# A change to a kernel

A Trainium2 kernel in raw Bass. Each change is traced through the code before it is run; then its result is given, and at the end why.

## The inputs

From the reference program:

~~~python
D_MODEL = 1024
BATCH = 1
SEQ = 256
DEPTH = 2
GRID_W = 64
CTX_LEN = 256
LN_EPS = 1e-5
D_CONV = 512
CONV_WIDTH = 31
N_Q_HEADS = 8
N_KV_HEADS = 2
HEAD_DIM = 64
WINDOW = 128
BLOCK = 128
ROPE_BASE = 10000.0
D_ATTN = N_Q_HEADS * HEAD_DIM
D_KV = N_KV_HEADS * HEAD_DIM
N_MLSTM_HEADS = 4
MLSTM_HEAD_DIM = 128
D_MLSTM = N_MLSTM_HEADS * MLSTM_HEAD_DIM
CHUNK = 64
N_GATE_COLS = 2 * 2 * N_MLSTM_HEADS
N_BRANCHES = 3
IN_SPLITS = (2 * D_CONV, D_ATTN, D_KV, D_KV, D_MLSTM, D_MLSTM, D_MLSTM, D_MLSTM, N_GATE_COLS, N_BRANCHES * D_MODEL)
D_IN = 2 * D_CONV + D_ATTN + 2 * D_KV + 4 * D_MLSTM + N_GATE_COLS + N_BRANCHES * D_MODEL
N_EXPERTS = 16
N_GROUPS = 4
EXPERTS_PER_GROUP = N_EXPERTS // N_GROUPS
TOP_K = 2
D_EXPERT = 512
kernel_name = "hybrid_conv_swa_mlstm_moe_dit"
_drawn_inputs = setup_inputs
def setup_inputs(seed: int = 0) -> dict:
    key = jax.random.key(seed)
    ks = iter(jax.random.split(key, 40))
    f32 = jnp.float32
    def nrm(shape, scale):
        return jax.random.normal(next(ks), shape, f32) * scale
    D = D_MODEL
    beta = (8.0 * DEPTH) ** -0.25
    f_bias = jnp.linspace(3.0, 6.0, N_MLSTM_HEADS, dtype=f32)
    ig_b = nrm((DEPTH, 2, N_MLSTM_HEADS), 0.1)
    fg_b = f_bias + nrm((DEPTH, 2, N_MLSTM_HEADS), 0.1)
    return {
        "x": nrm((BATCH, SEQ, D), 1.0),
        "c": nrm((BATCH, D), 1.0),
        "ctx": nrm((BATCH, CTX_LEN, D), 1.0),
        "c_ctx": nrm((D,), 1.0),
        "ln_in_g": 1.0 + nrm((D,), 0.02),
        "ln_in_b": nrm((D,), 0.02),
        "w_router": nrm((D, N_EXPERTS), D ** -0.5),
        "b_router": nrm((N_EXPERTS,), 0.01),
        "w_mod": nrm((DEPTH, D, 6 * D), D ** -0.5),
        "b_mod": nrm((DEPTH, 6 * D), 0.02),
        "w_in": nrm((DEPTH, D, D_IN), D ** -0.5),
        "conv_w": nrm((DEPTH, CONV_WIDTH, D_CONV), CONV_WIDTH ** -0.5),
        "conv_b": nrm((DEPTH, D_CONV), 0.02),
        "conv_ln_g": 1.0 + nrm((DEPTH, D_CONV), 0.02),
        "conv_ln_b": nrm((DEPTH, D_CONV), 0.02),
        "w_a_out": nrm((DEPTH, D_CONV, D), D_CONV ** -0.5),
        "attn_sink": nrm((DEPTH, N_Q_HEADS), 0.5),
        "w_b_out": nrm((DEPTH, D_ATTN, D), D_ATTN ** -0.5),
        "mlstm_gate_b": jnp.stack([ig_b, fg_b], axis=2),
        "mlstm_norm_g": 1.0 + nrm((DEPTH, D_MLSTM), 0.02),
        "w_c_out": nrm((DEPTH, D_MLSTM, D), D_MLSTM ** -0.5),
        "w_out": nrm((DEPTH, D, D), beta * D ** -0.5),
        "ln1_g": 1.0 + nrm((DEPTH, D), 0.02),
        "ln1_b": nrm((DEPTH, D), 0.02),
        "moe_w_gu": nrm((DEPTH, N_EXPERTS, D, 2 * D_EXPERT), D ** -0.5),
        "moe_w_dn": nrm((DEPTH, N_EXPERTS, D_EXPERT, D), beta * D_EXPERT ** -0.5),
        "ln2_g": 1.0 + nrm((DEPTH, D), 0.02),
        "ln2_b": nrm((DEPTH, D), 0.02),
    }
def setup_inputs(seed=0):
    import zlib
    import numpy as np
    out = dict(_drawn_inputs(seed))
    spreads = {}
    factors = {'conv_b': 6.042,
     'conv_ln_g': 7.382,
     'conv_ln_b': 8.0,
     'attn_sink': 22.82,
     'mlstm_norm_g': 7.351}
    for name, (base, spread) in spreads.items():
        noise = np.random.default_rng([zlib.crc32(name.encode()), seed]).standard_normal(out[name].shape)
        drawn = base * np.exp(spread * noise) if base else spread * noise
        out[name] = __import__('jax').numpy.asarray(drawn.astype(out[name].dtype))
    for name, factor in factors.items():
        out[name] = (out[name] * factor).astype(out[name].dtype)
    return out
~~~

## The kernel

This version passes the check below. Parts that the changes do not touch are left out, as marked.

~~~python
from contextlib import ExitStack
import numpy as np
import concourse.bass as bass
from concourse import mybir
F32 = mybir.dt.float32
ALU = mybir.AluOpType
ACT = mybir.ActivationFunctionType
AX_X = mybir.AxisListType.X
P = 128
D = 1024
KD = D // P
DEPTH = 2
S_LAT, S_CTX = 256, 256
T = S_LAT + S_CTX
TT = T // P
D_CONV, TAPS = 512, 31
PAD = TAPS // 2
CT = D_CONV // P
# ... lines 19 to 21 left out
NE, NG, EPG, DE, TOP_K = 16, 4, 4, 512, 2
# ... lines 23 to 26 left out
K_SCALE = MH ** -0.5
# ... lines 28 to 30 left out
BANKS = 8
ROTATED = 7
MOD_BANK = 7
CAP = P // 4
QUAD = P // CAP
NX = KD + FT
MAX_BLOCKS = 48
# ... lines 38 to 41 left out
SH1, SC1, G1, SH2, SC2, G2 = 0, 8, 16, 24, 32, 40
N_MOD = 6 * KD
# ... lines 44 to 113 left out
def psum_order():
    order = [("c",), ("prep",)]
    order += [("tr1", 0, 0, k) for k in range(KD // 2)]
    order += [("tr1", 0, 1, k) for k in range(2)] + [("modt", 0)]
    for l in range(DEPTH):
        nt = token_tiles(l)
# ... lines 120 to 155 left out
        for h in range(nt // 2):
            order += [("tr2", l, h, k) for k in range(KD // 2)]
            order += [("nat", l, 0, c) for c in range(2)] if h else []
# ... lines 159 to 168 stand in the diff
        if b is None:
            b, turn = turn % ROTATED, turn + 1
        place[key] = (b, uses[b])
        uses[b] += 1
    return order, place
# ... lines 174 to 180 stand in the diff
    rows = [np.stack([token + 1, 2 * token + c + 1, 0 * token], 2).reshape(P, 3 * TT) for c in range(2)]
    return np.concatenate([blocks_from, places, *rows, p // CAP - QUAD, block_row], 1).astype(np.float32)
def host_constants():
    nf = DH // 4
    inv = ROPE_BASE ** (-np.arange(nf, dtype=np.float32) / np.float32(nf))
    pos = np.arange(S_LAT)
    row, col = pos // GRID_W, pos % GRID_W
    d = np.arange(P) % DH
    ang = np.where((d < DH // 2)[:, None], row[None, :], col[None, :]).astype(np.float32) * inv[d % nf][:, None]
    second = (d % (2 * nf)) >= nf
    cos, sin = np.cos(ang), np.where(second[:, None], np.sin(ang), -np.sin(ang))
    partner = np.arange(P) + np.where(second, -nf, nf)
    perm = np.zeros((P, P), np.float32)
# ... lines 194 to 209 left out
def build(nc, a, out):
    order, place = psum_order()
    with ExitStack() as ctx:
        def sb(name, shape):
            return ctx.enter_context(nc.sbuf_tensor(name, shape, F32))
        H = sb("H", [P, TT, D])
# ... lines 216 to 218 left out
        upad = sb("upad", [P, CT, 2, S_LAT + 2 * PAD])
        convT = sb("convT", [P, CT, T])
        qkT = sb("qkT", [P, 6, T])
        v_tok = sb("v_tok", [P, TT, NKV * DH])
        mqk = sb("mqk", [P, 8, T])
# ... lines 224 to 228 left out
        ident = sb("ident", [P, P])
        perm = sb("perm", [P, P])
        before = sb("before", [P, P])
# ... lines 232 to 279 left out
        y_row = ctx.enter_context(nc.sbuf_tensor("y_row", [P, MAX_BLOCKS], mybir.dt.uint32))
        expert_id = ctx.enter_context(nc.sbuf_tensor("expert_id", [1, MAX_BLOCKS], mybir.dt.int32))
        blocks_to = ctx.enter_context(nc.sbuf_tensor("blocks_to", [1, NE], mybir.dt.int32))
        n_blocks = [blocks(l) for l in range(DEPTH)]
        n_quads = [block_quads(l) for l in range(DEPTH)]
        us = nc.dram_tensor("us", [T, D], F32).ap()
        ys = nc.dram_tensor("ys", [T * TOP_K * QUAD, D // QUAD], F32).ap()
# ... lines 287 to 297 left out
        y_tok = [buf.rearrange("p a b -> p (a b)")[:, u * 2 * D:(u + 1) * 2 * D] for buf in (arena[:, :, :], yab[:, :, :])
# ... lines 299 to 308 left out
        o += 2 * TT * (MAX_BLOCKS + 1)
        in_block = routing[:, o:o + 2 * TT * MAX_BLOCKS].rearrange("p (c t b) -> p c t b", c=2, t=TT)
        o += 2 * TT * MAX_BLOCKS
# ... lines 312 to 317 left out
        table = routing[:, o:o + 3 * MAX_BLOCKS]
        o += 3 * MAX_BLOCKS
        no_row = routing[:, o:o + MAX_BLOCKS]
        o += MAX_BLOCKS
# ... lines 322 to 338 stand in the diff
        hT_blk = v_tok[:, 0:2, :]
        staging = [buf[:, 2 * x:2 * x + 2, :].rearrange("p a b -> p (a b)") for buf in (yab, uT, arena) for x in range(4)]
        ln_rows = mo_tok[:, :, :, :].rearrange("p a b c -> p (a b c)")
        ln_g, ln_b = ln_rows[:, 0:D], ln_rows[:, D:2 * D]
        def ln_rows_of(w):
            return (ln_g, ln_b) if w % 2 == 0 else g_rows
        g_rows = [qkT[:, 4:6, :].rearrange("p a b -> p (a b)"),
                  upad[:, :, :, :].rearrange("p a b c -> p (a b c)")[:, 0:D]]
        tri_buf = upad[:, :, :, :].rearrange("p a b c -> p (a b c)")[:, 0:2 * TT * P]\
            .rearrange("p (u s t) -> p u s t", u=2, s=TT)
        r_cover = convT[0:1, 0:2, :].rearrange("p a b -> p (a b)")[:, 0:MAX_BLOCKS * NE].rearrange("p (b e) -> p b e", e=NE)
        mod_rows = upad[:, :, :, :].rearrange("p a b c -> p (a b c)")[:, 2 * TT * P:2 * TT * P + 512]
        router_rows = upad[:, :, :, :].rearrange("p a b c -> p (a b c)")[:, 2 * TT * P:2 * TT * P + T]
# ... lines 352 to 355 left out
        psum = [ctx.enter_context(nc.psum_tensor(f"psum{b}", [P, 512], F32)) for b in range(BANKS)]
        def sem(name):
            return ctx.enter_context(nc.semaphore(name))
# ... lines 359 to 366 left out
        rows_used = sem("ln_rows_used")
# ... lines 368 to 386 left out
        G_BANK, D_BANK, H_BANK, X_BANK = (0, 1), (2, 3), (4, 5), (6, 7)
        quads_ready = [sem(f"quad_transposes_ready{i}") for i in range(2)]
        quads_drained = [sem(f"quad_transposes_drained{i}") for i in range(2)]
        up_drained = sem("block_up_drained")
        silu_ready = sem("block_silu_ready")
        hidT_ready, hidT_drained = sem("block_hidden_transposed"), sem("block_hidden_drained")
        down_drained = sem("block_down_drained")
# ... lines 394 to 398 left out
        us_stored = [sem(f"token_rows_stored{t}") for t in range(TT)]
        route_row_loaded, routed = sem("routing_constants_loaded"), sem("slot_rows_ready")
# ... lines 401 to 406 stand in the diff
            return psum[place[key][0]]
        def wait_ready(eng, *key):
# ... lines 409 to 412 left out
        def wait_drained(eng, *key):
            eng.wait_ge(drained[place[key][0]], place[key][1] + 1)
        def ready_of(*key):
            return ready[place[key][0]]
        def drained_of(*key):
# ... lines 418 to 423 stand in the diff
            return sum((n + 1 - u) // 2 for n in n_blocks[:l])
        win = [a["w_in"][l].rearrange("(k p) n -> p k n", p=P) for l in range(DEPTH)]
# ... lines 426 to 522 left out
        def _(sp):
            def load(key):
# ... lines 525 to 527 left out
                if kind == "mod":
                    u, half = key[2:]
# ... lines 530 to 539 left out
                elif kind == "kk":
# ... lines 541 to 543 left out
                    for dst, src in copies[2:4]:
                        sp.dma_start(dst, src).then_inc(k_copy_loaded, 16)
# ... lines 546 to 560 left out
                for dst, src in pairs:
                    sp.dma_start(dst, src).then_inc(loaded[s], 16)
            def load_when_free(key):
                n = index[key]
                if key == ("a", 1, 0):
                    for t in range(2):
                        sp.wait_ge(gathered[t], 16)
# ... lines 568 to 579 left out
            def load_expert(l):
                parts = expert_parts(l)
                for x in range(NX):
# ... lines 583 to 585 left out
                    sp.dma_start(ring[:, n % NS, (x % 2) * D:(x % 2 + 1) * D], parts[x][0]).then_inc(w_loaded[x], 16)
                nt = token_tiles(l)
                for e in range(1, NE):
                    for x in range(4 if e == 1 else 0, NX):
# ... lines 590 to 593 left out
                        elif x == 8:
                            sp.wait_ge(quads_ready[1], quad_base[l] + 1)
# ... lines 596 to 598 left out
            for dst, src in first_small:
                sp.dma_start(dst, src).then_inc(c_rows_loaded, 16)
# ... lines 601 to 613 left out
            for t in range(2):
                sp.wait_ge(h_ready, sum(NORM_TILES) - 1 + t)
                sp.dma_start(out[0, t * P:(t + 1) * P, :], H[:, t, :]).then_inc(out_sent, 16)
# ... lines 617 to 622 left out
        def _(pool):
            def load_norm_rows(w):
                pool.wait_ge(rows_used, w)
# ... lines 626 to 628 left out
            def dispatch_and_collect(l):
                nt, nb, nquad = token_tiles(l), n_blocks[l], n_quads[l]
# ... lines 631 to 637 left out
                def gather_quad(p):
                    if p >= 3:
                        pool.wait_ge(quads_ready[1], quad_base[l] + p - 1)
                    pool.indirect_dma_start(x_blk[:, p % 2, :], None, us, bass.IndirectOffsetOnAxis(x_row[:, p:p + 1], 0),
                                            bounds_check=T - 1, oob_is_err=False)\
                        .then_inc(quad_loaded[p % 2], 16)
                pool.wait_ge(routed, 2 * l + 1)
# ... lines 645 to 655 stand in the diff
                    if b >= 2:
                        pool.wait_ge(hidT_ready, base + b - 1)
                    nc.gpsimd.tensor_tensor(hid_blk[:, u, :], gated_blk[:, u, :], silu_blk[:, u, :], ALU.mult)\
                        .then_inc(up_drained, 1)
                hidden(0)
                for b in range(nb):
                    if b + 1 < nb:
# ... lines 663 to 675 stand in the diff
                               a[name].rearrange("b (t p) d -> p (b t) d", p=P)).then_inc(x_loaded[tile], 16)
            wait_ready(pool, "gate", 0, 0)
# ... lines 678 to 680 left out
            for dst, src in setup:
                pool.dma_start(dst, src).then_inc(setup_loaded, 16)
            for l in range(DEPTH):
# ... lines 684 to 693 left out
                pool.dma_start(route_row, a["k_route"]).then_inc(route_row_loaded, 16)
# ... lines 695 to 705 left out
        def _(pe):
            def mm(dst, lhsT, rhs, start=True, stop=True):
                return nc.tensor.matmul(dst, lhsT, rhs, start=start, stop=stop)
# ... lines 709 to 726 left out
            for l in range(DEPTH):
                nt = token_tiles(l)
                n = nt * P
                def modulation(x):
                    if x is None:
                        return
                    m, u, half = x
# ... lines 734 to 751 left out
                def transposes(which, h, first=0, last_k=KD // 2):
                    pe.wait_ge(h_ready, 2 * (norm_halves(2 * l + which) + h + 1))
# ... lines 754 to 817 left out
                for c in range(4):
                    wait_slot(pe, "mqk", l, c)
# ... lines 820 to 896 left out
                wait_bank(pe, "cols", l)
                for i in range(8):
                    src = grow[0:64, 5 if i < 4 else 6, (i % 4) * P:(i % 4 + 1) * P]
                    last = nc.tensor.transpose(bank("cols", l)[:, i * 64:(i + 1) * 64], src, ident[0:64, 0:64])
                done(last, "cols", l)
                for t in range(8):
                    wait_drained(pe, "mqk", l, t)
# ... lines 904 to 906 left out
                for i in range(len(UNITS) + 2):
# ... lines 908 to 913 left out
                    if 0 <= i - 2 < len(UNITS):
# ... lines 915 to 917 left out
                        for half in range(nt // 2):
                            wait_bank(pe, "hv", l, m, half)
# ... lines 920 to 951 left out
                for j in range(KD):
                    cols = (j % 2) * P
# ... lines 954 to 968 left out
                def gate_rows(which, first):
                    for g in gate_groups(l):
                        wait_drained(pe, "modt", g)
                    for c in range(nt):
                        key = ("g1" if which == 0 else "g2", l, c)
                        wait_bank(pe, *key)
                        for j in range(4):
                            last = mm(bank(*key)[:, j * P:(j + 1) * P],
                                      modT[:, l, first + 4 * (c % 2) + j, c // 2:c // 2 + 1].broadcast_to([P, P]),
                                      ident[:, :])
                        done(last, *key)
# ... lines 980 to 999 left out
                for h in range(nt // 2):
# ... lines 1001 to 1005 left out
                    for k in range(KD):
# ... lines 1007 to 1009 left out
                        last = mm(bank(*key)[q:q + 32, 0:256], wrouter[:, k, :], uT[:, k, h * 256:(h + 1) * 256],
# ... lines 1011 to 1015 left out
                for t in range(nt):
                    last = mm(bank("scores", l)[:, t * NE:(t + 1) * NE], router_rows[:, t * P:(t + 1) * P],
                              select[:, 0:NE])
                done(last, "scores", l)
                for t in range(nt // 2 - 1, nt):
# ... lines 1021 to 1026 stand in the diff
                mm(b[:, 0:(nt + 1) * NE], before[:, :], r_rank[:, 0:nt + 1, :].rearrange("p t e -> p (t e)"), True, False)
                for s in range(1, nt + 1):
                    last = mm(b[:, s * NE:(nt + 1) * NE], ones_mean[:, :],
# ... lines 1030 to 1039 left out
                def first_quad():
# ... lines 1041 to 1044 left out
                    pe.wait_ge(drained[X_BANK[0]], uses_until(("count", l))[X_BANK[0]])
                    if l == 0:
                        pe.wait_ge(mod_kept, len(MOD_GROUPS))
                    for i in range(2):
                        if quad_base[l]:
                            pe.wait_ge(quads_drained[i], quad_base[l])
# ... lines 1051 to 1055 left out
                        last.then_inc(quads_ready[i], 1)
                first_quad()
                pe.wait_ge(told_ready, l + 1)
                wait_bank(pe, "table", l)
                for c in range(2):
                    for t in range(nt):
                        for q in range(QUAD):
                            last = mm(bank("table", l)[q * CAP:(q + 1) * CAP, 0:3 * MAX_BLOCKS], in_place[:, c, t, :],
                                      told[:, c, t, :, :].rearrange("p s b -> p (s b)"), (c, t) == (0, 0),
                                      (c, t) == (1, nt - 1))
                done(last, "table", l)
                if l == 0:
                    modulation_columns(3)
                final = uses_until(("modt", 3) if l == 0 else ("table", l))
# ... lines 1070 to 1085 stand in the diff
                    for k in pieces:
# ... lines 1087 to 1093 stand in the diff
                def hidden_transposes(b):
# ... lines 1095 to 1101 stand in the diff
                    if base + b >= 2:
                        pe.wait_ge(down_drained, base + b - 1)
# ... lines 1104 to 1113 stand in the diff
                    loads_before = loads
                    if b:
                        up(b - 1, (6, 7), loads_before)
                    if b < nb:
                        e = pe.value_load(expert_id[0:1, b:b + 1], min_val=0, max_val=NE - 1)
                        loads = e * 16 + 16 * (NE * l + 1)
                        if b % QUAD == 0:
                            for i in range(2):
                                pe.wait_ge(quads_drained[i], qbase + b // QUAD + 1)
                        if base + b >= 2:
                            pe.wait_ge(up_drained, base + b - 1)
                        up(b, (0, 1, 2), loads)
                        if b == 0:
                            for bk, use in final.items():
                                pe.wait_ge(drained[bk], use)
                    if b:
# ... lines 1130 to 1143 stand in the diff
            def link(ins):
                chain[0] += 1
                ins.then_inc(act_chain, 1)
                act.wait_ge(act_chain, chain[0])
            f = nc.scalar.activation
            for dst, src in small:
                act.dma_start(dst, src).then_inc(rows_loaded, 16)
            wait_drained(act, "c")
            f(cT[:, :, MOD_AT:MOD_AT + 2], cT[:, :, MOD_AT:MOD_AT + 2], ACT.Silu).then_inc(c_ready, 1)
# ... lines 1153 to 1157 left out
            for l in range(DEPTH):
                nt = token_tiles(l)
                n = nt * P
                def keep_rows(g):
# ... lines 1162 to 1164 left out
                    f(mod_rows, psum[MOD_BANK][:, :], ACT.Copy).then_inc(mod_kept, 1)
# ... lines 1166 to 1214 left out
                for t in (4, 5, 0, 1, 2, 3):
                    w = T if t >= 4 else n
                    wait_ready(act, "qk", l, t)
                    f(qkT[:, t, 0:w], bank("qk", l, t)[:, 0:w], ACT.Copy).then_inc(drained_of("qk", l, t), 1)
# ... lines 1219 to 1222 left out
                for t in range(8):
                    w = n if t < 4 else T
                    wait_ready(act, "mqk", l, t)
                    f(mqk[:, t, 0:w], bank("mqk", l, t)[:, 0:w], ACT.Copy,
                      scale=1.0 if t < 4 else K_SCALE).then_inc(drained_of("mqk", l, t), 1)
# ... lines 1228 to 1247 left out
                f(grow[0:64, 6, :], grow[0:64, 4, :], ACT.Exp, scale=-1.0).then_inc(gate_em, 1)
                wait_drained(act, "mean", l)
                f(sq[:, :, 0:n], convT[:, :, 0:n], ACT.Square).then_inc(sq_ready, 1)
                act.wait_ge(rows_used, 2 * l + 1)
# ... lines 1252 to 1255 left out
                for j in range(CT):
                    f(yab[:, j, 0:n], convT[:, j, 0:n], ACT.Silu, bias=smallT[:, l, N_MOD + 8 + j:N_MOD + 9 + j],
                      scale=smallT[:, l, N_MOD + 4 + j:N_MOD + 5 + j]).then_inc(ya_ready, 1)
# ... lines 1259 to 1286 left out
                for t in range(nt):
                    wait_ready(act, "yb_rows", l, t)
                    f(yab[:, 4:8, t * P:(t + 1) * P], bank("yb_rows", l, t)[:, :].rearrange("p (c q) -> p c q", c=4),
                      ACT.Copy).then_inc(drained_of("yb_rows", l, t), 1)
# ... lines 1291 to 1308 left out
                f(hstat[:, 2, 0:NH * nt], hstat[:, 1, 0:NH * nt], ACT.Sqrt, bias=eps[:, :], scale=1.0 / MH)\
                    .then_inc(hstd, 1)
                for h in range(NH):
                    wait_ready(act, "yc", l, h)
                    f(yc[:, h, 0:n], bank("yc", l, h)[:, 0:n], ACT.Copy).then_inc(drained_of("yc", l, h), 1)
# ... lines 1314 to 1319 left out
                            .then_inc(drained_of(key, l, j), 1)
                def gate_rows(which):
# ... lines 1322 to 1328 stand in the diff
                wait_ready(act, "scores", l)
                f(r_sc[:, 0:nt, :], bank("scores", l)[:, 0:nt * NE].rearrange("p (t e) -> p t e", t=nt),
                  ACT.Sigmoid).then_inc(drained_of("scores", l), 1)
                for t in range(nt // 2 - 1, nt):
# ... lines 1333 to 1383 stand in the diff
        @block.vector
        def _(dve):
            v = nc.vector
            chain = [0]
            def link(ins):
                chain[0] += 1
                ins.then_inc(dve_chain, 1)
                dve.wait_ge(dve_chain, chain[0])
# ... lines 1392 to 1417 left out
            def gain_and_bias(w, t):
                l, which = divmod(w, 2)
                g_row, b_row = ln_rows_of(w)
                dve.wait_ge(ln_loaded, 32 * (w + 1))
                wait_ready(dve, "tr2" if which else "tr1", l, t // 2, KD // 2 - 1)
# ... lines 1423 to 1427 left out
                else:
                    ins.then_inc(rows_used, 1)
                    dve.wait_ge(rows_used, w + 1)
            def fold_norm(w):
                l, which = divmod(w, 2)
                sh, sc = (SH1, SC1) if which == 0 else (SH2, SC2)
                scale, shift = modT[:, l, sc:sc + KD, :], modT[:, l, sh:sh + KD, :]
# ... lines 1435 to 1451 left out
            for l in range(DEPTH):
# ... lines 1453 to 1455 left out
                def modulation(g):
                    wait_ready(dve, "modt", g)
                    group = MOD_GROUPS[g]
                    cols = bank("modt", g)[:, 0:8 * len(group)].rearrange("p (j s c) -> p j s c", j=4, c=2)
# ... lines 1460 to 1471 left out
                def modulate(which):
                    dve.wait_ge(folded, 2 * l + which + 1)
# ... lines 1474 to 1516 left out
                for t in range(6):
# ... lines 1518 to 1521 left out
                    v.tensor_tensor(qkT[:, t, 0:S_LAT], qkT[:, t, 0:S_LAT], partner, ALU.add).then_inc(rope_ready, 1)
# ... lines 1523 to 1558 left out
                v.tensor_tensor(convT[:, :, 0:n], convT[:, :, 0:n],
                                yab[:, 0:1, 0:n].broadcast_to([P, CT, n]), ALU.mult).then_inc(scaled_ready, 1)
# ... lines 1561 to 1578 left out
                            ins = v.scalar_tensor_tensor(s_buf[:, b, :], bank("S", l, i)[:, :], A_SCALE, band[:, qt, :],
                                                         ALU.mult, ALU.add)
                        else:
                            ins = v.tensor_scalar(s_buf[:, b, k0:k1], bank("S", l, i)[:, k0:k1], A_SCALE, None, ALU.mult)
# ... lines 1583 to 1600 left out
                wait_ready(dve, "cols", l)
                v.tensor_copy(gate_cols[:, :, :], bank("cols", l)[:, :].rearrange("p (i r) -> p i r", i=8))\
                    .then_inc(drained_of("cols", l), 1)
                wait_drained(dve, "cols", l)
# ... lines 1605 to 1624 left out
                def outputs(i):
                    h, d = UNITS[i]
                    r = 32 * d + h
                    for half in range(nt // 2):
                        b = bank("hv", l, i, half)
                        wait_ready(dve, "hv", l, i, half)
# ... lines 1631 to 1635 left out
                        for t in range(2):
                            dst = hacc[:, 2 * half + t, h, :]
# ... lines 1638 to 1642 left out
                        last.then_inc(drained_of("hv", l, i, half), 1)
                        wait_drained(dve, "hv", l, i, half)
# ... lines 1645 to 1674 left out
                for j in range(KD):
                    for b, (key, gkey) in enumerate((("ya", "bga"), ("yb", "bgb"), ("yc_", "bgc"))):
                        wait_ready(dve, key, l, j)
                        wait_drained(dve, gkey, l, j)
                        dst = merged[:, j, 0:n] if b == 0 else sig[:, 6, 0:n]
# ... lines 1680 to 1688 left out
                for h in range(nt // 2):
                    for c in range(4):
# ... lines 1691 to 1696 left out
                        hh = H[:, 2 * h:2 * h + 2, c * 256:(c + 1) * 256]
                        g = g_rows[h][:, c * 256:(c + 1) * 256].unsqueeze(1).broadcast_to([P, 2, 256])
# ... lines 1699 to 1701 left out
                        link(v.tensor_tensor(hh, hh, tmp, ALU.add))
                    norm_half(2 * l + 1, h)
# ... lines 1704 to 1709 stand in the diff
                rk = r_rank[:, 0:nt, :].rearrange("p t (g e) -> p t g e", g=NG)
                link(v.tensor_tensor(r_sel[:, 0:nt, :], r_sc[:, 0:nt, :],
                                     b_router[:, :].unsqueeze(1).broadcast_to([P, nt, NE]), ALU.add))
# ... lines 1713 to 1751 left out
                nb, steps = n_blocks[l], nt * P // CAP - 1
# ... lines 1753 to 1793 left out
                for c in range(2):
                    v.scalar_tensor_tensor(in_place[:, c, 0:nt, :],
                                           r_place[:, c, 0:nt].unsqueeze(2).broadcast_to([P, nt, CAP]), float(CAP),
                                           place_in_block.unsqueeze(1).broadcast_to([P, nt, CAP]), ALU.add, ALU.is_equal)
                    last = v.tensor_tensor(told[:, c, 0:nt, :, :],
                                           in_block[:, c, 0:nt, :].unsqueeze(2).broadcast_to([P, nt, 3, MAX_BLOCKS]),
                                           r_told[:, c, 0:nt, :].unsqueeze(3).broadcast_to([P, nt, 3, MAX_BLOCKS]), ALU.mult)
                last.then_inc(told_ready, 1)
                dve.wait_ge(quads_ready[1], quad_base[l] + 1)
                v.tensor_copy(xT_blk[:, 0, 4:8, :], psum[X_BANK[1]][:, :].rearrange("p (k t) -> p k t", k=4))\
                    .then_inc(quads_drained[1], 1)
# ... lines 1805 to 1822 stand in the diff
                    before_e = dve.value_load(blocks_to[0:1, e - 1:e], min_val=1, max_val=n_blocks[l])
                    for x in range(NX):
                        dve.wait_ge(w_staged[x], 16 * ((NE - 1) * l + e))
                        dve.wait_ge(w_used[x], before_e + blk_base[l])
                        n = index[("expert", l, x // 2)]
                        v.tensor_copy(ring[:, n % NS, (x % 2) * D:(x % 2 + 1) * D], staging[x]).then_inc(w_loaded[x], 16)
# ... lines 1829 to 1836 stand in the diff
                    link(v.tensor_tensor(y, y, g_rows[t // 2], ALU.mult))
                    link(v.tensor_tensor(H[:, t, :], H[:, t, :], y, ALU.add))
# ... lines 1839 to 1847 left out
            for t in range(2):
# ... lines 1849 to 1852 left out
                v.scalar_tensor_tensor(H[:, t, :], H[:, t, :], rstd[:, t:t + 1], ln_b, ALU.mult, ALU.add).then_inc(h_ready, 1)
# ... lines 1854 to 1870 left out
~~~

## The check

Each version is built for the chip and then run in the instruction-level simulator with its race detector on. The run must end, and the outputs must be finite and agree with the reference within bounds. A version can fail by a data race, a semaphore race, a deadlock, NaN or inf, wrong values, a read of memory that it has not written, or a refusal by the build. The simulator fills memory that was never written with NaN and refuses most reads of bytes that still belong to an earlier tile.

## Change 1, to the kernel above

~~~diff
--- before.py
+++ after.py
@@ -159,10 +159,11 @@
             order += [("router", l, h)]
         order += [("scores", l)]
         order += [("nat", l, t, c) for t in range(nt // 2 - 1, nt) for c in range(2)]
+        order += [("g2", l, c) for c in range(nt) if l]
         order += [("count", l)]
         order += [("table", l)]
         order += [("modt", 3)] if l == 0 else []
-        order += [("g2", l, c) for c in range(nt)]
+        order += [("g2", l, c) for c in range(nt) if l == 0]
     place, uses, turn = {}, [0] * ROTATED, 0
     for key in order:
         b = fixed_bank(key)
@@ -174,7 +175,7 @@
 def route_constants():
     p = np.arange(P)[:, None]
     blocks_from = np.broadcast_to(CAP * np.arange(MAX_BLOCKS + 1)[None, :], (P, MAX_BLOCKS + 1))
-    places = np.broadcast_to(np.arange(P)[None, :], (P, P))
+    places = np.broadcast_to(np.arange(S_LAT)[None, :], (P, S_LAT))
     token = p + P * np.arange(TT)[None, :]
     block_row = np.broadcast_to(np.concatenate([np.arange(MAX_BLOCKS), CAP * np.arange(1, QUAD * TT)])[None, :],
                                 (P, MAX_BLOCKS + QUAD * TT - 1))
@@ -322,17 +323,19 @@
         x_row_f, y_row_f = routing[:, o:o + MAX_BLOCKS], routing[:, o + MAX_BLOCKS:o + 2 * MAX_BLOCKS]
         assert o + 2 * MAX_BLOCKS <= 7 * T
         w_slot = table[:, 2 * MAX_BLOCKS:3 * MAX_BLOCKS]
-        route_row = mqk[:, 7, 0:MAX_BLOCKS + 1 + P + 6 * TT + 1 + MAX_BLOCKS + QUAD * TT - 1]
+        route_row = mqk[:, 7, 0:MAX_BLOCKS + 1 + S_LAT + 6 * TT + 1 + MAX_BLOCKS + QUAD * TT - 1]
         o = MAX_BLOCKS + 1
-        block_from, place_row = route_row[:, 0:o], route_row[:, o:o + P]
-        place_in_block = place_row[:, 0:CAP]
-        o += P
+        block_from, latent_row = route_row[:, 0:o], route_row[:, o:o + S_LAT]
+        place_row, place_in_block = latent_row[:, 0:P], latent_row[:, 0:CAP]
+        o += S_LAT
         r_told = route_row[:, o:o + 6 * TT].rearrange("p (c t s) -> p c t s", c=2, s=3)
         o += 6 * TT
         quarter_row, block_ids, block_ends = route_row[:, o:o + 1], route_row[:, o + 1:o + 1 + MAX_BLOCKS], route_row[:, o + 1 + MAX_BLOCKS:]
         x_blk = convT[:, :, :].rearrange("p a b -> p (a b)").rearrange("p (u d) -> p u d", u=2)
         xT_blk = mo_tok[:, :, :, :].rearrange("p a b c -> p (a b c)").rearrange("p (u k t) -> p u k t", u=2, k=KD)
         y_blk = qkT[:, 0, :].rearrange("p (u c) -> p u c", u=2)
+        to_token = qkT[:, 1, :].rearrange("p (u t) -> p u t", u=2)
+        g2_last = upad[:, :, :, :].rearrange("p a b c -> p (a b c)")[:, D:2 * D]
         silu_blk = qkT[:, 2, 0:2 * P].rearrange("p (u c) -> p u c", u=2)
         gated_blk = qkT[:, 2, 2 * P:4 * P].rearrange("p (u c) -> p u c", u=2)
         hid_blk = qkT[:, 3, 0:2 * P].rearrange("p (u c) -> p u c", u=2)
@@ -401,6 +404,7 @@
         y_stored = [sem(f"block_output_stored{u}") for u in range(2)]
         picked, counted, told_ready = sem("choices_ready"), sem("slots_ready"), sem("slots_told")
         first_told = sem("first_quad_told")
+        to_token_ready, block_added = sem("block_to_token_ready"), sem("block_added_to_tokens")
         gathered = [sem(f"outputs_gathered{t}") for t in range(TT)]
         dve_chain, act_chain, out_sent = sem("dve_chain"), sem("act_chain"), sem("out_sent")
         def bank(*key):
@@ -418,6 +422,16 @@
             return drained[place[key][0]]
         blk_base = [sum(n_blocks[:l]) for l in range(DEPTH)]
         quad_base = [sum(n_quads[:l]) for l in range(DEPTH)]
+        def up_bank(l, b):
+            return psum[0][:, (b % 2) * 2 * P:(b % 2 + 1) * 2 * P] if l else psum[G_BANK[b % 2]][:, 0:2 * P]
+        def down_bank(l, b):
+            return psum[1][:, (b % 2) * 2 * P:(b % 2 + 1) * 2 * P] if l else psum[D_BANK[b % 2]][:, 0:2 * P]
+        def hidden_bank(l, b):
+            return psum[2][:, (b % 2) * P:(b % 2 + 1) * P] if l else psum[H_BANK[b % 2]][:, 0:P]
+        def quad_bank(l, p, i):
+            return psum[3] if l and p else psum[X_BANK[i]]
+        def token_bank(t, half):
+            return psum[4 + 2 * t + half]
         def quads_before(l, u):
             return sum((n - 1 + u) // 2 for n in n_quads[:l])
         def stores_before(l, u):
@@ -645,11 +659,14 @@
                 for t in range(nt):
                     pool.wait_ge(us_stored[t], 16 * (l + 1))
                 gather_quad(1)
-                pool.wait_ge(routed, 2 * l + 2)
-                if l:
-                    for t in range(TT):
-                        pool.wait_ge(gathered[t], 16)
+                if l == 0:
+                    pool.wait_ge(routed, 2)
                 base = blk_base[l]
+                def block_to_token(b):
+                    if b >= 2:
+                        pool.wait_ge(block_added, b - 1)
+                    nc.gpsimd.tensor_scalar(to_token[:, b % 2, :], latent_row, x_row_f[:, b:b + 1], w_slot[:, b:b + 1],
+                                            ALU.is_equal, ALU.mult).then_inc(to_token_ready, 1)
                 def hidden(b):
                     u = b % 2
                     pool.wait_ge(silu_ready, base + b + 1)
@@ -663,13 +680,16 @@
                         hidden(b + 1)
                     if b % QUAD == 0 and b // QUAD + 2 < nquad:
                         gather_quad(b // QUAD + 2)
+                    if l:
+                        block_to_token(b)
+                        continue
                     pool.wait_ge(down_drained, base + b + 1)
                     pool.indirect_dma_start(ys, bass.IndirectOffsetOnAxis(y_row[:, b:b + 1], 0), y_blk[:, b % 2, :], None,
                                             bounds_check=QUAD * TOP_K * T - 1, oob_is_err=False)\
                         .then_inc(y_stored[b % 2], 16)
                 pool.wait_ge(up_ready, blk_base[l] + nb)
-                for t in range(nt):
-                    pool.wait_ge(gathered[t], 16 * (l + 1))
+                for t in range(nt if l == 0 else 0):
+                    pool.wait_ge(gathered[t], 16)
                 load_norm_rows(2 * l + 2)
             for tile, (name, n) in enumerate((("x", S_LAT // P), ("ctx", S_CTX // P))):
                 pool.dma_start(H[:, 2 * tile:2 * tile + 2, :],
@@ -1021,6 +1041,8 @@
                     natural(t)
                 if l == 0:
                     modulation(MOD_HALVES[3][0])
+                else:
+                    gate_rows(1, G2)
                 pe.wait_ge(picked, l + 1)
                 wait_bank(pe, "count", l)
                 b = bank("count", l)
@@ -1070,16 +1092,16 @@
                 pe.wait_ge(drained[G_BANK[0]], final[G_BANK[0]])
                 nb, nquad = n_blocks[l], n_quads[l]
                 base, qbase = blk_base[l], quad_base[l]
-                def quad_transposes(p):
+                def quad_transposes(p, i):
                     u = p % 2
                     pe.wait_ge(quad_loaded[u], 16 * (quads_before(l, u) + (p + 1) // 2))
-                    for i in range(2):
-                        if qbase + p:
-                            pe.wait_ge(quads_drained[i], qbase + p)
-                        for k in range(4):
-                            last = nc.tensor.transpose(psum[X_BANK[i]][:, k * P:(k + 1) * P],
-                                                       x_blk[:, u, (4 * i + k) * P:(4 * i + k + 1) * P], ident[:, :])
-                        last.then_inc(quads_ready[i], 1)
+                    pe.wait_ge(quads_drained[i], qbase + p)
+                    if l:
+                        pe.wait_ge(quads_drained[1 - i], qbase + p + i)
+                    for k in range(4):
+                        last = nc.tensor.transpose(quad_bank(l, p, i)[:, k * P:(k + 1) * P],
+                                                   x_blk[:, u, (4 * i + k) * P:(4 * i + k + 1) * P], ident[:, :])
+                    last.then_inc(quads_ready[i], 1)
                 def part(x):
                     return ring[:, index[("expert", l, x // 2)] % NS, (x % 2) * D:(x % 2 + 1) * D]
                 def up(b, pieces, loads):
@@ -1087,7 +1109,7 @@
                         pe.wait_ge(w_loaded[k], loads)
                         w = part(k).rearrange("p (g n) -> p g n", g=2)
                         for q in range(QUAD):
-                            last = mm(psum[G_BANK[b % 2]][q * CAP:(q + 1) * CAP, 0:2 * P],
+                            last = mm(up_bank(l, b)[q * CAP:(q + 1) * CAP, :],
                                       xT_blk[:, (b // QUAD) % 2, k, (b % QUAD) * CAP:(b % QUAD + 1) * CAP],
                                       w[:, :, q * P:(q + 1) * P], k == 0, k == KD - 1)
                         last.then_inc(w_used[k], 1)
@@ -1095,7 +1117,7 @@
                     pe.wait_ge(up_drained, base + b + 1)
                     if base + b >= 2:
                         pe.wait_ge(hidT_drained, base + b - 1)
-                    nc.tensor.transpose(psum[H_BANK[b % 2]][:, 0:P], hid_blk[:, b % 2, :], ident[:, :])\
+                    nc.tensor.transpose(hidden_bank(l, b), hid_blk[:, b % 2, :], ident[:, :])\
                         .then_inc(hidT_ready, 1)
                 def down(b, loads):
                     pe.wait_ge(hidT_drained, base + b + 1)
@@ -1104,10 +1126,19 @@
                     for x in range(FT):
                         pe.wait_ge(w_loaded[KD + x], loads)
                         for q in range(QUAD):
-                            last = mm(psum[D_BANK[b % 2]][q * CAP:(q + 1) * CAP, 0:2 * P],
+                            last = mm(down_bank(l, b)[q * CAP:(q + 1) * CAP, :],
                                       hT_blk[:, b % 2, x * CAP:(x + 1) * CAP],
                                       part(KD + x)[:, q * 2 * P:(q + 1) * 2 * P], x == 0, x == FT - 1)
                         last.then_inc(w_used[KD + x], 1)
+                def add_to_tokens(b):
+                    pe.wait_ge(down_drained, base + b + 1)
+                    pe.wait_ge(to_token_ready, b + 1)
+                    for t in range(nt):
+                        for q in (0, 2, 1, 3):
+                            rows = slice(q * CAP, (q + 1) * CAP)
+                            last = mm(token_bank(t, q // 2)[:, (q % 2) * 2 * P:(q % 2 + 1) * 2 * P],
+                                      to_token[rows, b % 2, t * P:(t + 1) * P], y_blk[rows, b % 2, :], b == 0, b == nb - 1)
+                    last.then_inc(block_added, 1)
                 pe.wait_ge(counted, l + 1)
                 loads = None
                 for b in range(nb + 1):
@@ -1130,14 +1161,19 @@
                         hidden_transposes(b - 1)
                     if b < nb:
                         up(b, (3, 4), loads)
-                        if b % QUAD == 0 and b // QUAD + 1 < nquad:
-                            quad_transposes(b // QUAD + 1)
+                        if b % QUAD in (1, 2) and b // QUAD + 1 < nquad:
+                            quad_transposes(b // QUAD + 1, b % QUAD - 1)
+                    if l and b >= 2:
+                        add_to_tokens(b - 2)
                     if b:
                         down(b - 1, loads_before)
                     if b < nb:
                         up(b, (5,), loads)
                 pe.wait_ge(down_drained, base + nb)
-                gate_rows(1, G2)
+                if l == 0:
+                    gate_rows(1, G2)
+                else:
+                    add_to_tokens(nb - 1)
         @block.scalar
         def _(act):
             chain = [0]
@@ -1322,7 +1358,8 @@
                     for c in range(nt // 2 * 2):
                         key = ("g1" if which == 0 else "g2", l, c)
                         wait_ready(act, *key)
-                        f(g_rows[c // 2][:, (c % 2) * 512:(c % 2 + 1) * 512], bank(*key)[:, :], ACT.Copy)\
+                        dst = g2_last if which and l else g_rows[c // 2]
+                        f(dst[:, (c % 2) * 512:(c % 2 + 1) * 512], bank(*key)[:, :], ACT.Copy)\
                             .then_inc(drained_of(*key), 1)
                 gate_rows(0)
                 norm_and_modulate(1)
@@ -1333,51 +1370,58 @@
                     natural(t)
                 if l == 0:
                     keep_rows(3)
+                else:
+                    gate_rows(1)
                 nb, nquad = n_blocks[l], n_quads[l]
                 base, qbase = blk_base[l], quad_base[l]
                 def quad_copy(p, i):
                     act.wait_ge(quads_ready[i], qbase + p + 1)
                     if p >= 2:
                         act.wait_ge(up_ready, base + QUAD * (p - 1))
-                    f(xT_blk[:, p % 2, 4 * i:4 * i + 4, :], psum[X_BANK[i]][:, :].rearrange("p (k t) -> p k t", k=4), ACT.Copy)\
+                    f(xT_blk[:, p % 2, 4 * i:4 * i + 4, :], quad_bank(l, p, i)[:, :].rearrange("p (k t) -> p k t", k=4), ACT.Copy)\
                         .then_inc(quads_drained[i], 1)
                 def hidden_copy(b):
                     act.wait_ge(hidT_ready, base + b + 1)
                     if b >= 2:
                         act.wait_ge(down_ready, base + b - 1)
-                    f(hT_blk[:, b % 2, :], psum[H_BANK[b % 2]][:, 0:P], ACT.Copy).then_inc(hidT_drained, 1)
+                    f(hT_blk[:, b % 2, :], hidden_bank(l, b), ACT.Copy).then_inc(hidT_drained, 1)
                 def silu(b):
                     act.wait_ge(up_ready, base + b + 1)
                     if b >= 2:
                         act.wait_ge(up_drained, base + b - 1)
-                    f(silu_blk[:, b % 2, :], psum[G_BANK[b % 2]][:, 0:P], ACT.Silu)
-                    f(gated_blk[:, b % 2, :], psum[G_BANK[b % 2]][:, P:2 * P], ACT.Copy).then_inc(silu_ready, 1)
+                    f(silu_blk[:, b % 2, :], up_bank(l, b)[:, 0:P], ACT.Silu)
+                    f(gated_blk[:, b % 2, :], up_bank(l, b)[:, P:2 * P], ACT.Copy).then_inc(silu_ready, 1)
                 def output(b):
                     act.wait_ge(down_ready, base + b + 1)
                     u = b % 2
+                    if l:
+                        if b >= 2:
+                            act.wait_ge(block_added, b - 1)
+                        f(y_blk[:, u, :], down_bank(l, b), ACT.Copy).then_inc(down_drained, 1)
+                        return
                     if b >= 2:
-                        act.wait_ge(y_stored[u], 16 * (stores_before(l, u) + b // 2))
-                    f(y_blk[:, u, :], psum[D_BANK[u]][:, 0:2 * P], ACT.Copy, scale=w_slot[:, b:b + 1]).then_inc(down_drained, 1)
+                        act.wait_ge(y_stored[u], 16 * (b // 2))
+                    f(y_blk[:, u, :], down_bank(l, b), ACT.Copy, scale=w_slot[:, b:b + 1]).then_inc(down_drained, 1)
                 f(table_row[:, :], eps[:, :], ACT.Silu)
                 quad_copy(0, 0)
                 for b in range(nb + 1):
                     if b:
                         silu(b - 1)
                         hidden_copy(b - 1)
-                    if b % QUAD == 0 and b // QUAD + 1 < nquad:
-                        quad_copy(b // QUAD + 1, 0)
-                        quad_copy(b // QUAD + 1, 1)
+                    if b < nb and b % QUAD in (1, 2) and b // QUAD + 1 < nquad:
+                        quad_copy(b // QUAD + 1, b % QUAD - 1)
                     if b == 1:
                         act.wait_ge(routed, 2 * l + 1)
                     if b:
                         output(b - 1)
-                for u in range(2):
-                    act.wait_ge(y_stored[u], 16 * stores_before(l + 1, u))
-                for t in range(nt):
-                    act.dma_start(y_tok[t], ys[TOP_K * QUAD * P * t:TOP_K * QUAD * P * (t + 1), :].rearrange("(p r) d -> p (r d)", p=P))\
-                        .then_inc(gathered[t], 16)
-                act.wait_ge(rows_used, 2 * l + 2)
-                gate_rows(1)
+                if l == 0:
+                    for u in range(2):
+                        act.wait_ge(y_stored[u], 16 * stores_before(l + 1, u))
+                    for t in range(nt):
+                        act.dma_start(y_tok[t], ys[TOP_K * QUAD * P * t:TOP_K * QUAD * P * (t + 1), :].rearrange("(p r) d -> p (r d)", p=P))\
+                            .then_inc(gathered[t], 16)
+                    act.wait_ge(rows_used, 2 * l + 2)
+                    gate_rows(1)
             for t in range(2):
                 act.wait_ge(ln_var, norm_halves(2 * DEPTH) + t + 1)
                 f(sd[:, t:t + 1], mv[:, t:t + 1, 1], ACT.Sqrt, bias=eps[:, :]).then_inc(ln_std, 1)
@@ -1704,6 +1748,8 @@
                 modulate(1)
                 v.memset(gate_cols[:, 0:4, :], 0.0)
                 v.memset(gate_cols[:, 6, :], 0.0)
+                if l:
+                    v.memset(convT[:, :, :], 0.0)
                 link(v.memset(r_rank[:, nt, :], 0.0))
                 wait_drained(dve, "scores", l)
                 rs = r_sel[:, 0:nt, :].rearrange("p t (g e) -> p t g e", g=NG)
@@ -1805,18 +1851,15 @@
                 wait_ready(dve, "table", l)
                 v.tensor_copy(table, bank("table", l)[:, 0:3 * MAX_BLOCKS]).then_inc(drained_of("table", l), 1)
                 wait_drained(dve, "table", l)
-                if l:
-                    for u in range(2):
-                        dve.wait_ge(y_stored[u], 16 * stores_before(l, u))
                 link(v.tensor_scalar(no_row, table[:, 0:MAX_BLOCKS], 0.5, NO_ROW, ALU.is_lt, ALU.mult))
                 link(v.scalar_tensor_tensor(x_row_f, table[:, 0:MAX_BLOCKS], -1.0, no_row, ALU.add, ALU.add))
                 for i in range(QUAD):
                     last = v.tensor_copy(x_row[i * CAP:(i + 1) * CAP, :], x_row_f[i * CAP:(i + 1) * CAP, i:MAX_BLOCKS:QUAD])
                 last.then_inc(routed, 1)
-                link(v.tensor_scalar(no_row, no_row, quarter_row, None, ALU.add))
-                link(v.scalar_tensor_tensor(y_row_f, table[:, MAX_BLOCKS:2 * MAX_BLOCKS], float(QUAD), no_row, ALU.mult, ALU.add))
-                v.tensor_copy(y_row[:, :], y_row_f).then_inc(routed, 1)
                 if l == 0:
+                    link(v.tensor_scalar(no_row, no_row, quarter_row, None, ALU.add))
+                    link(v.scalar_tensor_tensor(y_row_f, table[:, MAX_BLOCKS:2 * MAX_BLOCKS], float(QUAD), no_row, ALU.mult, ALU.add))
+                    v.tensor_copy(y_row[:, :], y_row_f).then_inc(routed, 1)
                     modulation(3)
                 dve.wait_ge(counted, l + 1)
                 for e in range(1, NE):
@@ -1829,8 +1872,17 @@
                     if 0 <= e - FIRST_GAIN < nt:
                         gain_and_bias(2 * l + 1, e - FIRST_GAIN)
                 def add_experts(t):
+                    y = y_tok[t][:, 0:D]
+                    if l:
+                        dve.wait_ge(block_added, n_blocks[l])
+                        for half in range(2):
+                            wait_drained(dve, "g2", l, half)
+                            cols = slice(half * 512, (half + 1) * 512)
+                            last = v.tensor_tensor(y[:, cols], token_bank(t, half)[:, :], g2_last[:, cols], ALU.mult)
+                        link(last)
+                        link(v.tensor_tensor(H[:, t, :], H[:, t, :], y, ALU.add))
+                        return
                     dve.wait_ge(gathered[t], 16 * (l + 1))
-                    y = y_tok[t][:, 0:D]
                     link(v.tensor_tensor(y, y, y_tok[t][:, D:2 * D], ALU.add))
                     for c in range(2):
                         wait_drained(dve, "g2", l, 2 * (t // 2) + c)
~~~

### Trace

1. Hunks in order.
 - `psum_order`: for l=1 the g2 keys move ahead of count and table; for l=0 they stay last.
 - `places` grows from 128 to 256 columns, and `route_row` in `mqk[:, 7]` widens with it.
 - New views: `to_token` = `qkT[:, 1, :]`, and `g2_last` = `upad` flat 1024:2048.
 - New semaphores: `to_token_ready`, `block_added`.
 - Bank helpers at l=1: up in bank 0, down in 1, hidden in 2, later quads in 3, token sums in 4..7.
 - Pool at l=1: builds `to_token` and no longer scatters to `ys`.
 - PE: g2 rows come early at l=1, quad transposes are split over b%4 = 1 and 2, and `add_to_tokens` is added.
 - ACT: g2 copies come early, outputs are unscaled at l=1, and there are no `y_tok` loads at l=1.
 - DVE: `convT` is zeroed, there is no `y_row` at l=1, and `add_experts` reads PSUM.

2. Constants. The width is 49 + 256 + 24 + 1 + 63 = 393, which fits the 512 columns of `mqk[:, 7]`. The host concatenates in the same order: 49, 256, 24, 1, 48+15. `place_in_block` is still the first 32 values. The declaration of `k_route` is left out.

3. Does `g2_last` overwrite live data? `router_rows` is `upad` 1024:1536, read by PE for scores. ACT first executes `wait_ready(act, "scores", l)`, and only later the g2 copies. That wait closes it. `g_rows[1]` is 0:1024, so it is disjoint, and dropping the `rows_used` wait is harmless at l=1.

4. `routed` counts. Layer 0 adds 2 and layer 1 adds 1, for a total of 3. Pool and ACT wait for 2*1+1 = 3. Pool reads `x_row_f` and `w_slot` after that; both were linked or drained on DVE beforehand. The comparison row lives in `route_row`, whose DMA wait is in lines left out.

5. `to_token` reuse. For b=2 Pool waits for `block_added` >= 1, which the last matmul of `add_to_tokens(0)` raises. PE waits for `to_token_ready` >= b+1. The operands are SBUF, two per-partition scalars of one dtype, so Pool may run it.

6. Quads, p=1 at l=1. PE at b=1 waits for both drained counters at qbase+1 and fills bank 3. ACT at b=1 copies it. PE at b=2, i=1, waits for `quads_drained[0]` >= qbase+2, then refills bank 3. ACT copies that at b=2. At b=4 PE needs both at qbase+2, which has been met. A middle trip, p=2 at b=5, has the same shape; `quad_copy(2, 0)` needs `up_ready` >= base+4, already passed. The last quad has its first block at 4p < nb, so trips 4p-3 and 4p-2 exist. No deadlock here.

7. `y_blk` and bank 1. `output(2)` waits for `block_added` >= 1. `add_to_tokens(b-2)` waits for `down_drained` >= base+b-1 ahead of `down(b-1)`, so bank 1 is drained before its next write. Bank 2: `down(b-1)` waited for `hidT_drained` before the next hidden transpose, so it is ordered too.

8. Bank 0. PE at b=1 finishes `up(0, (6, 7))`, then starts `up(1, (0, 1, 2))` in columns 256:512. The `up_drained` wait applies only to block b-2, and at base+b >= 2 it is `up_drained` >= base+b-1, meaning block b-2. Meanwhile ACT runs `silu(0)` on columns 0:256 of the same bank and quadrants. The bytes are disjoint, yet no line orders the two engines. The Trainium skill's PSUM page says disjoint columns of one bank × quadrant still collide. This is a real hazard, and whether it is reported depends on bank-level checking and overlap.

9. Token banks against quad 0. `token_bank(1, ...)` is 6 and 7, where quad 0 sat. At b=0 PE waits for both quad drains at qbase+1, and the first token sum is at b=2. Closed. Whether the shifted rotation puts count or table on an X bank depends on `fixed_bank` and orders left out.

10. Accumulation in the token banks, by hand, t=0. The loop is `for q in (0, 2, 1, 3)` with start `b == 0`.
 - b=0, q=0: bank 4, columns 0:256, start=True. Data written, bits set.
 - b=0, q=2: bank 5, columns 0:256, start=True.
 - b=0, q=1: bank 4, columns 256:512, start=True.
 - b=0, q=3: bank 5, columns 256:512, start=True.

 Each output covers 128 partitions, all four quadrants.

11. Is the second start harmless because its columns differ? The Trainium skill's PSUM page says a first-flag matmul clears the written bits of the whole 2 KiB bank over the quadrants written, leaving data in place. So q=1 clears the bits of columns 0:256 in bank 4, and q=3 does the same in bank 5. At b=1, q=0 runs with start False on clear bits and overwrites: the block 0 sum in columns 0:256 is gone. The same happens for q=2. Columns 256:512 keep their bits and add correctly. From b=2 on, all halves accumulate.

12. What is lost? t=1 repeats it in banks 6 and 7. Block 0 holds up to 32 slots of an expert, and its weighted output is missing in feature quarters 0 and 2 of those tokens. Nothing restores it: `add_experts` multiplies the bank straight by `g2_last` and adds to H. The result feeds the last norm and the output. The values stay finite.

13. Row tiles. q=0 and q=1 use different row tiles and write the same bank with only the q=2 matmul between. The page calls overlap of such writes an error, and no semaphore separates them. This is possible, depending on timing.

14. NaN from padding rows. `to_token` is zero there, but 0 × NaN would spread. `v.memset(convT[:, :, :], 0.0)` precedes the gathers through `routed`, so skipped rows hold finite data. `r_cover` uses partition 0 only and is finite.

15. Tail. DVE waits for `block_added` >= n_blocks; PE emits nb-1 of them in trips 2..nb plus one final, nb in all. `y` lies in a former staging buffer, overwritten after the DVE copies and behind that wait. Pool's norm load waits for `up_ready`, after the last read of `xT_blk`.

16. Weighing. The cleared written bits lose block 0's contribution on every schedule. The bank 0 and row-tile overlaps are real hazards that would show as a race if bank overlap is flagged. The certain fault ranks first: finite but wrong outputs are expected.

Verdict before the run: it gives wrong values (chance of passing: 10 in 100).

### Result

The version failed with a data race.

~~~text
PsumBankConflict: PSUM bank conflict (core 0): Activation READ(psum0) and the earlier PE WRITE(psum0) both use PSUM bank 0, partitions 0-31, and nothing orders them: the earlier instruction is PE instruction #5094 and engine Activation is only synchronized with PE instructions through #5085.
Prior Instruction I-9377 :  PE Matmult wait:S[expert_part_loaded2]>=R[PE_tmp_9364] out=[dt.float32@psum0_set+256:[[512, 32], [1, 256]]] in=[dt.float32@ring_set+6144:[[12288, 128], [512, 2], [1, 128]], dt.float32@mo_tok_set+288:[[2048, 128], [1, 32]]] start_tensor_calc=False stop_tensor_calc=False tile_size=(128, 32) tile_position=(0, 0) 
Current Instruction I-13597 : ACT Activation wait:S[expert_part_used7]>=48 out=[dt.float32@qkT_set+1024:[[3072, 128], [1, 128]]] in=[dt.float32@psum0_set:[[512, 128], [1, 128]], 0, 1, 0] func=ActivationFunctionType.Silu 
~~~

## Why change 1 failed

Another version passed the same check. Against the failing version (the hunks that bear on the fault; 5 others are left out):

~~~diff
--- before.py
+++ after.py
@@ -423,15 +423,15 @@
         blk_base = [sum(n_blocks[:l]) for l in range(DEPTH)]
         quad_base = [sum(n_quads[:l]) for l in range(DEPTH)]
         def up_bank(l, b):
-            return psum[0][:, (b % 2) * 2 * P:(b % 2 + 1) * 2 * P] if l else psum[G_BANK[b % 2]][:, 0:2 * P]
+            return psum[G_BANK[b % 2]][:, 0:2 * P]
         def down_bank(l, b):
-            return psum[1][:, (b % 2) * 2 * P:(b % 2 + 1) * 2 * P] if l else psum[D_BANK[b % 2]][:, 0:2 * P]
+            return psum[D_BANK[0 if l else b % 2]][:, 0:2 * P]
         def hidden_bank(l, b):
-            return psum[2][:, (b % 2) * P:(b % 2 + 1) * P] if l else psum[H_BANK[b % 2]][:, 0:P]
+            return psum[D_BANK[1] if l else H_BANK[b % 2]][:, 0:P]
         def quad_bank(l, p, i):
-            return psum[3] if l and p else psum[X_BANK[i]]
-        def token_bank(t, half):
-            return psum[4 + 2 * t + half]
+            return psum[D_BANK[1]] if l and p else psum[X_BANK[i]]
+        def token_bank(t, q):
+            return psum[QUAD + q][:, t * 2 * P:(t + 1) * 2 * P]
         def quads_before(l, u):
             return sum((n - 1 + u) // 2 for n in n_quads[:l])
         def stores_before(l, u):
@@ -1134,11 +1141,12 @@
                     pe.wait_ge(down_drained, base + b + 1)
                     pe.wait_ge(to_token_ready, b + 1)
                     for t in range(nt):
-                        for q in (0, 2, 1, 3):
+                        for q in range(QUAD):
                             rows = slice(q * CAP, (q + 1) * CAP)
-                            last = mm(token_bank(t, q // 2)[:, (q % 2) * 2 * P:(q % 2 + 1) * 2 * P],
-                                      to_token[rows, b % 2, t * P:(t + 1) * P], y_blk[rows, b % 2, :], b == 0, b == nb - 1)
-                    last.then_inc(block_added, 1)
+                            last = mm(token_bank(t, q), to_token[rows, b % 2, t * P:(t + 1) * P], y_blk[rows, b % 2, :],
+                                      (b, t) == (0, 0), (b, t) == (nb - 1, nt - 1))
+                            if t == nt - 1:
+                                last.then_inc(block_added, 1)
                 pe.wait_ge(counted, l + 1)
                 loads = None
                 for b in range(nb + 1):
~~~

The pair is the up projection of block 1 of layer 1 and the silu of block 0. `up_bank` at `l` puts both parities in `psum[0]`. In trip b=1, PE runs `up(0, (6, 7))` and then `up(1, (0, 1, 2))`. The named write is `psum0_set+256`, columns 256:512. Its input `mo_tok_set+288` is 2*128+32, that is k=2 of block 1 in the quad. ACT's `silu(0)` reads columns 0:128 after `up_ready`, printed as `expert_part_used7` >= 48; that fits base 47, likely, since `blocks(l)` is not printed. The count comes from the k=7 piece of block 0, so it orders nothing after it. PE's own wait, `up_drained` >= base+b-1, covers only blocks up to b-2.

The deciding rule stands in the message and on the Trainium skill's PSUM page: engines must be ordered by bank and quadrant, even on disjoint columns.

The repair's `return psum[G_BANK[b % 2]][:, 0:2 * P]` gives adjacent blocks separate banks, and the same `up_drained` wait then guards reuse. This cures the fault. By that page a chip would be harmed as well, when the accesses overlap: a collision error and mostly wrong read data (not run).

The trace in hindsight. The weighing in step 16 went wrong. Step 8 had the exact pair and the insufficient wait, but called its report dependent on "bank-level checking and overlap", and step 16 then put the lost sum first as the certain fault. It assumed that a race needs an actual overlap in time. The check as described runs with a race detector on, and step 8 had already shown that no line orders the two.

The trip order also settles the ranking. The conflict arises at b=1, while `if l and b >= 2: add_to_tokens(b - 2)` issues its first matmul only at b=2.

Steps 10 to 12 are sound by the PSUM page but not run to a result: the second `start` clears the bank's bits. The passing version removes this with `(b, t) == (0, 0)` and one bank per `q`. The row-tile hazard of step 13 is gone too, since `psum[QUAD + q]` gives each row tile its own bank.

To carry over. When a change packs two double-buffered halves into one PSUM bank, check that the producer waits for the previous block's reader, not only for the reader two blocks back. Rank an unordered bank pair by the loop trip at which it first occurs.
